# A change to a kernel

A Trainium2 kernel in Tile. Each change is traced through the code before it is run; then its result is given, and at the end why.

## The inputs

From the reference program:

~~~python
D_MODEL = 1024
BATCH = 1
SEQ = 512
DEPTH = 2
N_MIXERS = 2
SB_HEADS = 16
SB_HEAD_DIM = D_MODEL // SB_HEADS
SB_BLOCK = 128
RET_HEADS = 4
RET_QK_DIM = D_MODEL // RET_HEADS
RET_V_DIM = 2 * D_MODEL // RET_HEADS
RET_CHUNK = 128
ROPE_BASE = 10000.0
MLP_HIDDEN = 4 * D_MODEL
RMS_EPS = 1e-6
GN_EPS = 1e-6
N_SB_LAYERS = (DEPTH + N_MIXERS - 1) // N_MIXERS
N_RET_LAYERS = DEPTH // N_MIXERS
F32 = jnp.float32
DEPTH_2 = 1
CHUNK = 64
EPS = 1e-6
ATT_HEADS = 8
ATT_KV_HEADS = 2
ATT_HEAD_DIM = 64
IDX_HEADS = 8
IDX_HEAD_DIM = 64
TOPK_MAX = 256
Q_BLOCK = 128
MLSTM_HEADS = 4
MLSTM_QK_DIM = 64
MLSTM_V_DIM = 128
CONV_WIDTH = 4
MIX_A = ATT_HEADS * ATT_HEAD_DIM
MIX_B = MLSTM_HEADS * MLSTM_V_DIM
D_FF = 2816
D_IN = sum(SPLIT_WIDTHS)
_drawn_inputs = setup_inputs
def setup_inputs(seed=0):
    out = dict(first_inputs(seed))
    for name, value in second_inputs(seed + 1).items():
        if name != "x":
            out[name + "_2"] = value
    return out
def setup_inputs(seed=0):
    import zlib
    import numpy as np
    out = dict(_drawn_inputs(seed))
    spreads = {}
    factors = {'ffn1_norm_2': 5.055,
     'mix_norm_2': 3.714,
     'q_norm_2': 27.159,
     'k_norm_2': 27.619,
     'idx_k_norm_2': 26.335,
     'conv_b_2': 5.229,
     'b_i_2': 200.0,
     'b_f_2': 39.256,
     'm_head_norm_2': 47.407,
     'ffn2_norm_2': 21.759}
    for name, (base, spread) in spreads.items():
        noise = np.random.default_rng([zlib.crc32(name.encode()), seed]).standard_normal(out[name].shape)
        drawn = base * np.exp(spread * noise) if base else spread * noise
        out[name] = __import__('jax').numpy.asarray(drawn.astype(out[name].dtype))
    for name, factor in factors.items():
        out[name] = (out[name] * factor).astype(out[name].dtype)
    return out
~~~

## The kernel

This version passes the check below. Parts that the changes do not touch are left out, as marked.

~~~python
import math
import numpy as np
import concourse.bass as bass
from concourse import mybir
F32 = mybir.dt.float32
F32R = mybir.dt.float32r
I32 = mybir.dt.int32
BF16 = mybir.dt.bfloat16
AF = mybir.ActivationFunctionType
ALU = mybir.AluOpType
AX = mybir.AxisListType
S = 512
D = 1024
KT = 8
EPS = 1e-6
TOPK = min(256, S // 4)
# ... lines 17 to 23 stand in the diff
LAG = 4
N1 = 6
N2 = 10
ZB = 1
V1 = 4
OL = 1
FR = 0.5
PVD = 3
HL = 6
AH = 0
GP = 3
C1 = 8
C2 = 4
ML = 2
AT = 2
ZT = 1
S1 = 16
S2 = 18
GAS = 1
C0 = 2
G1 = 2
FIRST = [(0, 512), (512, 1024), (1024, 2048)]
MO = 2
WARM = 6
AHEAD = 2
WAHEAD = 5
WT = 2
GC = 2
CHUNKS = {
    "C": [(3, 256, 0, 256), (2, 256, 256, 512)],
    "B": [(1, 128, 0, 384)],
    "A": [(0, 0, 0, 512)],
}
WIDTH = {"A": 512, "B": 384, "C": 512}
FRONT = {"A": 0, "B": 0, "C": 128}
class Pair:
    def __init__(self, hi, lo):
        self.hi, self.lo = hi, lo
    def __getitem__(self, k):
        return Pair(self.hi[k], self.lo[k])
WOPS = [("11", "b11"), ("S1", "t1"), ("S2", "t2"), ("12", "b21"), ("S3", "t3"), ("S4", "b22"), ("22", "t4")]
# ... lines 65 to 71 stand in the diff
        self.n = 0
        self.pos = 0
        self.raw_at = 0
        self.prep_at = 0
        self.raws = {}
        self.sums = {}
        self.whi = {}
        self.wraw = set()
        self.ready = {}
        self.uid = 0
        self.stop_at = None
    def h(self, dt=F32, p=128, n=512):
        return self.hp.tile([p, n], dt, name="h", tag="h")
    def hpair(self, p=128, n=512):
        return Pair(self.h(F32R, p, n), self.h(F32R, p, n))
    def col(self, n=4, p=128):
        return self.sp.tile([p, n], F32, name="c", tag="c")
    def ps(self, tag, p=128, n=512):
        return self.pp.tile([p, n], F32, name="ps_" + tag, tag=tag, bufs={"m": 3, "z": 4, "o": 1}[tag])
    def const(self, name, shape, dt=F32):
        return self.cp.tile(shape, dt, name=name, tag=name)
    def mm3(self, ps, lhs, rhs, first, last, skip=False):
        mm = self.nc.tensor.matmul
        mm(ps, lhs.hi, rhs.lo, start=first, stop=False, skip_group_check=skip)
        mm(ps, lhs.lo, rhs.hi, start=False, stop=False, skip_group_check=skip)
        mm(ps, lhs.hi, rhs.hi, start=False, stop=last, skip_group_check=skip)
    def mm2(self, ps, stack, rhs, first, last):
        mm = self.nc.tensor.matmul
        mm(ps, stack, rhs.lo, start=first, stop=False)
        mm(ps, stack, rhs.hi, start=False, stop=last)
    def stack(self, f, scale=None):
        nc = self.nc
        out = []
        for b in range(2):
            t = self.h(F32R)
            a = slice(64 * b, 64 * b + 64)
            o = slice(64 - 64 * b, 128 - 64 * b)
            if scale is None:
                nc.scalar.activation(t[a], f[a], AF.Copy)
                nc.vector.tensor_tensor(t[o], f[a], t[a].bitcast(F32), ALU.subtract)
            else:
                nc.scalar.activation(t[a], f[a], AF.Copy, scale=scale[a])
                nc.vector.scalar_tensor_tensor(t[o], f[a], scale[a], t[a].bitcast(F32), ALU.mult, ALU.subtract)
            out.append(t)
        return out
    def doubled(self, f):
        nc = self.nc
        out = []
        for b in range(2):
            t, lo = self.h(F32R), self.h(F32R)
            a = slice(64 * b, 64 * b + 64)
            o = slice(64 - 64 * b, 128 - 64 * b)
            nc.gpsimd.memset(lo[o].bitcast(F32), 0.0)
            nc.scalar.activation(t[a], f[a], AF.Copy)
            nc.vector.tensor_tensor(lo[a], f[a], t[a].bitcast(F32), ALU.subtract)
            nc.vector.tensor_copy(t[o], t[a])
            out.append(Pair(t, lo))
        return out
    def split(self, x):
        p = self.hpair(n=x.shape[-1])
        self.nc.scalar.activation(p.hi, x, AF.Copy)
        self.nc.vector.tensor_tensor(p.lo, x, p.hi.bitcast(F32), ALU.subtract)
        return p
    def panels(self, name, idxs, wino=False):
        for i in idxs:
            k = len(self.seq)
            self.seq.append((name, i))
            if wino:
                self.wraw.add(k)
                for x in range(7):
                    self.subs.append((name, k, x, None))
                continue
            w = self.d[name].shape[2]
            n = 1 if w <= 1024 else 2
            for q in range(n):
                self.subs.append((name, k, q * (w // n), w // n))
    def load_ahead(self, upto):
        while self.raw_at < min(upto, len(self.seq)):
            name, i = self.seq[self.raw_at]
            src = self.d[name]
            t = self.wp.tile([128, src.shape[2]], F32, name="raw", tag="raw", bufs=RAWS)
# ... lines 153 to 168 left out
    def prep(self, ahead=AHEAD):
# ... lines 170 to 188 left out
        hi = self.wp.tile([128, w], F32R, name="whi", tag="whi", bufs=HALVES)
        lo = self.wp.tile([128, w], F32R, name="wlo", tag="wlo", bufs=HALVES)
# ... lines 191 to 196 left out
    def w_src(self, n):
        name, k, x, _ = self.subs[n]
        key = WOPS[x][0]
        if key[0] == "S":
# ... lines 201 to 203 left out
    def w_sum(self, n):
        if n >= len(self.subs) or self.subs[n][3] is not None:
            return
        _, k, x, _ = self.subs[n]
# ... lines 208 to 213 left out
    def w_hi(self, n):
# ... lines 215 to 218 left out
        t = self.wp.tile([128, 1024], F32R, name=tag, tag=tag, bufs=HALVES)
# ... lines 220 to 236 left out
    def w_banks(self, any512):
        out = [self.ps("z") for _ in range(4)]
# ... lines 239 to 263 left out
    def w_unit(self, name, T, banks, done):
# ... lines 265 to 283 left out
        for x, (dst, (_, y)) in enumerate(zip((a, p, b, a, c, b, c), WOPS)):
# ... lines 285 to 304 left out
    def g_tokens_turn(self, name, X, done):
        w = [self.next(name) for _ in range(4)]
# ... lines 307 to 321 left out
    def atom(self):
        self.n += 1
        while self.pend and self.pend[0][0] <= self.n:
            _, f, a = self.pend.pop(0)
# ... lines 326 to 328 left out
    def flush(self):
        while self.pend:
            _, f, a = self.pend.pop(0)
            f(*a)
    def weave(self, main, chains=()):
        n = 0
        for _ in main:
# ... lines 336 to 340 left out
    def rsqrt_col(self, v):
# ... lines 342 to 347 left out
        for _ in range(3):
# ... lines 349 to 361 left out
    def sumsq(self, box, m, x, scale=1.0):
# ... lines 363 to 369 left out
        while len(box) > (1 if m == KT - 1 else 2):
# ... lines 371 to 434 left out
    def mlp(self, layer, hh, X, box, nxt):
# ... lines 436 to 473 left out
        def main():
            for grp in range(4):
                for m in range(0, 8, 2):
                    if grp == 0 and m < 2 * GC:
# ... lines 478 to 480 left out
                        if m == 2 * GC - 2:
                            for _ in ops:
# ... lines 483 to 492 left out
    def sb(self, nxt):
# ... lines 494 to 497 left out
        for kt in range(KT):
# ... lines 499 to 502 left out
        for kt in range(KT):
# ... lines 504 to 506 left out
        hh = [None] * KT
# ... lines 508 to 512 left out
        def v_done(hf):
            def done(tt, ps):
                vs = [self.h(F32R) for _ in range(2)]
# ... lines 516 to 553 left out
        def filler():
# ... lines 555 to 558 left out
            for m in range(KT):
# ... lines 560 to 571 left out
        def pump(n):
            for _ in range(n):
# ... lines 574 to 703 left out
    def ret(self, hh, X, box, nxt, lift):
# ... lines 705 to 719 left out
        def rotate(h, which, p1, p2, sign=1.0):
            f = 1.0 if which == 0 else 1.0 / 16
            ts = [self.h() for _ in range(4)]
# ... lines 723 to 817 left out
        def out(pair):
            W = [Y[2 * pair + x, et] for x in range(2) for et in range(4)]
            for m in range(8):
                for x in range(m, min(m + 2, 8)):
                    if hh[x] is None:
                        hh[x] = self.h()
                        nc.sync.dma_start(out=hh[x], in_=self.spill[x])
# ... lines 825 to 844 left out
        def drain(c):
            for _ in c[0]:
                pass
        self.weave(proj(0), [[ops, WT]])
        for _ in ops:
            pass
        self.flush()
        for m in range(8):
            nc.sync.dma_start(out=self.spill[m], in_=hh[m])
# ... lines 854 to 868 left out
    def ffn(self, which, hh, X, st, nxt, lift, after=lambda: None):
# ... lines 870 to 905 left out
        def main():
            for gi, grp in enumerate((range(0, 8), range(8, 16), range(16, 22))):
                for i in grp:
                    if i < GC:
# ... lines 910 to 913 left out
                        if i == GC - 1:
                            for _ in ops:
# ... lines 916 to 959 left out
    def mixer(self, hh, X, box, nxt):
# ... lines 961 to 1085 left out
        SQ = [self.h() for _ in range(4)]
# ... lines 1087 to 1106 left out
        YA = [self.h() for _ in range(4)]
# ... lines 1108 to 1123 left out
        for _ in mls[0]:
# ... lines 1125 to 1128 left out
        for _ in att[0]:
# ... lines 1130 to 1141 left out
        def seg5():
            w = [self.next("pa"), self.next("pa")]
            pss = [self.ps("m") for _ in range(3)]
# ... lines 1145 to 1180 left out
    def select(self, IQ, IK, late, BIAS):
# ... lines 1182 to 1200 left out
        for tb in (1, 2, 3):
# ... lines 1202 to 1204 left out
            for r in range(TOPK // 8):
                m = self.sp.tile([128, 8], F32, name="m8", tag="m8", bufs=4)
# ... lines 1207 to 1212 left out
    def attend_all(self, AQ, KD, AV, BIAS, YA, choose, st):
# ... lines 1214 to 1217 left out
        for tb in range(4):
# ... lines 1219 to 1223 left out
            for g in range(2):
# ... lines 1225 to 1230 left out
                for _ in prev:
                    yield
                prev = self.attend_values(tb, g, P, AV, YA)
        for _ in prev:
# ... lines 1235 to 1277 left out
    def gates(self, gw, fgx, out):
# ... lines 1279 to 1281 left out
        I = self.h()
# ... lines 1283 to 1320 left out
        for sb in range(4):
            row = v3(u)[:, sb]
            for tb in range(sb, 4):
                if tb > sb:
                    nr = self.hp.tile([4, 128], F32, name="urow", tag="urow", bufs=6)
# ... lines 1326 to 1418 left out
        def norm(h, r):
            num = NUM[h][0]
            rs = self.ps("o")
            self.spread(rs, lambda tt: r[:, 4 * tt + h:4 * tt + h + 1].to_broadcast([128, 128]))
            nc.vector.scalar_tensor_tensor(num, num, self.mhead[:, h:h + 1], rs, ALU.mult, ALU.mult)
            nc.vector.scalar_tensor_tensor(num, SO[h], 1.0, num, ALU.add, ALU.mult)
            YB[h] = self.split(num)
        for i in range(17):
            if i < 12:
                h, ch = items[i]
                if ch == "A":
                    spread_m(h)
                    yield
                weights(h, ch)
                yield
            if 1 <= i <= 12:
                products(*items[i - 1])
                yield
            if 3 <= i and i % 3 == 0 and i // 3 <= 4:
                values(i // 3 - 1)
                yield
            if 4 <= i and i % 3 == 1 and i // 3 <= 4:
                sums(i // 3 - 1)
                yield
        yield
        yield
        pd = columns(DEN)
        pq = columns(SQ)
        yield
        r = scales(pd, pq)
        yield
        yield
        while 3 not in SO:
            yield
        for h in range(4):
            norm(h, r)
            yield
    def build(self):
        nc = self.nc
        P = self.panels
        P("sbv", range(2))
        P("sbqk", range(V1 + 1))
        P("sbv", range(2, 4))
        P("sbqk", range(V1 + 1, 8))
        P("sbo", [0, 1])
        P("sbp", [0, 1])
        def mlp(l):
            for g in range(4):
                for i in range(g * 4, g * 4 + 4):
                    P(f"up{l}", [i], i >= GC)
                P(f"dn{l}", range(g * 4, g * 4 + 4))
        def ffn(w):
            for g in range(2):
                for i in range(g * 8, g * 8 + 8):
                    P(f"gu{w}", [i], i >= GC)
                P(f"fd{w}", range(g * 4, g * 4 + 4))
            P(f"gu{w}", range(16, 22), True)
            P(f"fe{w}", range(4))
        mlp(0)
        for h in range(4):
            P("retqk", [2 * h, 2 * h + 1], h > 0)
            P("retv", [2 * h, 2 * h + 1])
            P("retg", [2 * h, 2 * h + 1], True)
            if h >= 2:
                P("reto", range((h - 2) * 4, (h - 2) * 4 + 4))
        mlp(1)
        ffn(1)
        P("small", [0])
        P("iq", [0, 1])
        P("mx", [0, 1])
        P("mv", [0, 1])
        P("mo", range(MO // 2))
        P("ga", range(G1 // 2))
        P("mqk", [0])
        P("mo", range(MO // 2, 2))
        P("akv", [0])
        P("aq", [0, 1])
        P("ga", range(G1 // 2, 4))
        P("gb", range(4))
        P("pb", range(2))
# ... lines 1499 to 1505 stand in the diff
        for kt in range(KT):
            if kt in (1, 2, 4):
                w, src = self.first.pop(0)
                nc.sync.dma_start(out=w, in_=src)
            nc.sync.dma_start(out=self.xraw[kt // 4][:, kt % 4 * 512:kt % 4 * 512 + 512], in_=self.d["xT"][kt])
        ps = self.ps("o")
        for _ in range(WARM):
            nc.tensor.matmul(ps[:, 0:128], self.ident, self.xraw[0][:, 0:128], start=True, stop=True)
        self.identr = self.const("identr", [128, 128], F32R)
        nc.vector.tensor_copy(self.identr, self.ident)
        self.qg = self.const("qg", [128, 1])
        nc.vector.tensor_scalar(self.qg, self.g("qn", 0), 0.125, None, ALU.mult)
        self.mhead = self.const("mhead", [128, 4])
        nc.vector.tensor_scalar(self.mhead, self.gains[:, GAINS["mhead"]:GAINS["mhead"] + 4], 0.5, None, ALU.mult)
        self.gg = self.const("gg", [128, 8])
        for k in range(8):
            nc.vector.tensor_tensor(self.gg[:, k:k + 1], self.g("fin", k), self.g("f1", k), ALU.mult)
        box, box2 = [None], [None]
        def ready(gain, X, hh=None):
            def f(m, h):
                self.sumsq(box, m, h)
                X.append(self.gain_in(h, self.g(gain, m)))
            return f if hh is None else lambda m: f(m, hh[m])
        stop = self.stop_at
        X = []
        hh = self.sb(ready("mlp0", X))
        if stop == "sb":
            return hh
        X, Y = [], X
        self.mlp(0, hh, Y, box, ready("mix1", X, hh))
        if stop == "mlp0":
            return hh
        X, Y = [], X
        self.ret(hh, Y, box, ready("mlp1", X, hh), lambda k: self.lifted(hh[k], self.g("mix1", k)))
        if stop == "ret":
            return hh
        X, Y = [], X
        def both(m):
            self.sumsq(box, m, hh[m])
            self.sumsq(box2, m, hh[m], scale=self.g("fin", m))
            X.append(self.gain_in(hh[m], self.gg[:, m:m + 1]))
        self.mlp(1, hh, Y, box, both)
        st = {}
        def two_norms():
            r1 = st["r1"] = self.rstd_col(box)
            w = self.col()
            nc.vector.tensor_tensor(w, r1, r1, ALU.mult)
            nc.vector.scalar_tensor_tensor(w, self.mean_sq(box2), 1.0 / D, w, ALU.mult, ALU.mult)
            nc.vector.tensor_scalar(w, w, EPS, None, ALU.add)
            rr = st["rr"] = self.rsqrt_col(w)
            nc.vector.tensor_tensor(rr, rr, r1, ALU.mult)
        def spread_r():
            st["R"] = self.bcast(st["rr"])
        def residual():
            R1 = self.bcast(st["r1"])
            def one(kt):
                nc.vector.scalar_tensor_tensor(hh[kt], hh[kt], self.g("fin", kt), R1, ALU.mult, ALU.mult)
            for kt in range(KT):
                self.later(one, kt, lag=6 * kt + 6)
        self.later(two_norms, lag=N1)
        self.later(spread_r, lag=N2)
        X, Y = [], X
        self.ffn(1, hh, Y, st, ready("mixn", X, hh), lambda k: self.lifted(hh[k], self.gg[:, k:k + 1]), residual)
        if stop == "ffn1":
            return hh
        X, Y = [], X
        self.mixer(hh, Y, box, ready("f2", X, hh))
        if stop in ("mix", "dbg"):
            return hh
        st = {}
        self.norm_soon(st, box)
        self.ffn(2, hh, X, st, lambda m: nc.sync.dma_start(out=self.out[m], in_=hh[m]),
                 lambda k: self.lifted(hh[k], self.g("f2", k)))
        return None
GAINS = {}
_n = 0
for _name, _w in (("mix0", 8), ("mix1", 8), ("mlp0", 8), ("mlp1", 8), ("fin", 8), ("f1", 8), ("mixn", 8), ("f2", 8),
                  ("qn", 1), ("kn", 1), ("idxk", 1), ("convb", 4), ("convw", 16), ("mhead", 4), ("bi", 1), ("bf", 1)):
    GAINS[_name] = _n
    _n += _w
# ... lines 1586 to 1595 left out
def layout(x, w_sb_in, w_sb_out, w_ret_in, w_ret_out, g_mix, g_mlp, w_mlp_up, w_mlp_down, g_final,
           ffn1_norm_2, ffn1_w_gate_2, ffn1_w_up_2, ffn1_w_down_2, mix_norm_2, w_in_2, q_norm_2,
           k_norm_2, idx_k_norm_2, conv_w_2, conv_b_2, w_mq_2, w_mk_2, b_i_2, b_f_2, m_head_norm_2,
           w_proj_a_2, w_proj_b_2, w_out_2, ffn2_norm_2, ffn2_w_gate_2, ffn2_w_up_2, ffn2_w_down_2):
    f = np.float32
    d = {}
    d["xT"] = x[0].T.reshape(8, 128, S)
    def full(w, kt=8):
        u = _units(w, kt)
        return _pair(u.reshape(-1, 128, kt * 128))
    def woven(a, b):
        ua, ub = _units(a)[0], _units(b)[0]
        return _pair(np.stack([ua, ub], axis=1).reshape(-1, 128, 1024))
    def quarter(w):
        return _pair(_pair(_units(w, 4).reshape(-1, 128, 512)))
    def apart(w):
        return w.reshape(8, 128, -1)[[0, 2, 4, 6, 1, 3, 5, 7]].reshape(1024, -1)
    w = w_sb_in[0]
    d["sbqk"] = woven(w[:, :1024], w[:, 1024:2048])
    d["sbv"] = _tok(w[:, 2048:])
    d["sbo"] = quarter(w_sb_out[0][:512])
    d["sbp"] = np.concatenate([_pair(_pair(_pair(_units(w_sb_out[0][r:r + 256], 2)[0]))) for r in (512, 768)])
    for l in range(2):
        d[f"up{l}"] = full(apart(w_mlp_up[l]))
        d[f"dn{l}"] = full(w_mlp_down[l])
    w = w_ret_in[0]
    qk = np.concatenate([w[:, :1024].reshape(1024, 4, 256), w[:, 1024:2048].reshape(1024, 4, 256)], axis=2)
    d["retqk"] = full(apart(qk.reshape(1024, 2048)))
    d["retv"] = _tok(w[:, 2048:4096])
    d["retg"] = full(apart(w[:, 4096:]))
    d["reto"] = full(w_ret_out[0])
    for i, (wg, wu, wd) in ((1, (ffn1_w_gate_2[0], ffn1_w_up_2[0], ffn1_w_down_2[0])),
                            (2, (ffn2_w_gate_2[0], ffn2_w_up_2[0], ffn2_w_down_2[0]))):
        d[f"gu{i}"] = woven(apart(wg), apart(wu))
        d[f"fd{i}"] = full(wd[:2048])
        d[f"fe{i}"] = full(wd[2048:], 6)
    w = w_in_2[0]
    small = np.zeros((1024, 128), f)
    small[:, 0:64] = w[:, 1280:1344]
    small[:, 64:68] = w[:, 2376:2380]
    small[:, 68:76] = w[:, 1344:1352]
    small[:, 96:100] = w[:, 2380:2384]
    d["small"] = _units(small)[0]
    d["iq"] = full(w[:, 768:1280])
    d["akv"] = full(w[:, 512:768])
    d["aq"] = full(w[:, 0:512])
    d["mx"] = full(w[:, 1352:1864])
    d["mv"] = _tok(w[:, 1864:2376])
    d["mo"] = full(w[:, 2384:2896])
    d["ga"] = full(w[:, 2896:3920])
    d["gb"] = full(w[:, 3920:4944])
    mqk = [np.concatenate([m[h] for m in ((w_mq_2[0], w_mk_2[0]) if h % 2 == 0 else (w_mk_2[0], w_mq_2[0]))], axis=1) for h in range(4)]
    d["mqk"] = np.concatenate(mqk, axis=1).reshape(1, 128, 512)
    d["pa"], d["pb"] = quarter(w_proj_a_2[0]), quarter(w_proj_b_2[0])
    d["wo"] = full(w_out_2[0])
    g = np.zeros((128, NGAIN), f)
    def put(name, a):
        a = np.asarray(a)
        g[:a.shape[0], GAINS[name]:GAINS[name] + a.shape[1]] = a
    for name, vec in (("mix0", g_mix[0]), ("mix1", g_mix[1]), ("mlp0", g_mlp[0]), ("mlp1", g_mlp[1]), ("fin", g_final),
                      ("f1", ffn1_norm_2[0]), ("mixn", mix_norm_2[0]), ("f2", ffn2_norm_2[0]),
                      ("convb", conv_b_2[0]), ("mhead", m_head_norm_2[0])):
        put(name, vec.reshape(-1, 128).T)
    for name, vec in (("qn", q_norm_2[0]), ("kn", k_norm_2[0]), ("idxk", idx_k_norm_2[0])):
        put(name, np.concatenate([vec, vec]).reshape(128, 1))
    put("convw", conv_w_2[0].reshape(4, 4, 128).transpose(2, 1, 0).reshape(128, 16))
    put("bi", b_i_2[0].reshape(4, 1))
    put("bf", b_f_2[0].reshape(4, 1))
    d["gains"] = g
    d["ident"] = np.eye(128, dtype=f)
    d["onehot"] = np.repeat(np.eye(4, dtype=f), 128, axis=1)
    inv = (f(1.0) / (f(10000.0) ** np.linspace(0.0, 1.0, 128, dtype=f))).astype(f)
    ang = (inv[:, None] * np.arange(S, dtype=f)[None, :]).astype(f).astype(np.float64)
    d["rot"] = np.stack([np.cos(ang), np.sin(ang)]).astype(f)
    rel = np.arange(S)[None, :] - np.arange(128)[:, None]
    lg = np.log1p(-np.exp2(-5.0 - np.arange(4.0)))
    d["decay"] = np.stack([np.where(rel >= 0, np.exp(l * np.maximum(rel, 0)), 0.0) for l in lg]).astype(f)
    return {k: np.ascontiguousarray(a) for k, a in d.items()}
def trace(tc, d, out, stop=None, manual=False):
    import contextlib
# ... lines 1676 to 1682 stand in the diff
        b.stop_at = stop
        hh = b.build()
        if hh:
            for m in range(KT):
                tc.nc.sync.dma_start(out=out[m], in_=hh[m])
def kernel(**inputs):
    import concourse.bacc as bacc
    import concourse.tile as tile
    from concourse.bass_utils import run_bass_kernel_spmd
    arrays = layout(**{k: np.asarray(v) for k, v in inputs.items()})
    nc = bacc.Bacc("TRN2", target_bir_lowering=False, num_devices=1)
    d = {k: nc.dram_tensor(k, a.shape, mybir.dt.from_np(a.dtype), kind="ExternalInput").ap() for k, a in arrays.items()}
    out = nc.dram_tensor("outT", (8, 128, S), F32, kind="ExternalOutput").ap()
    with tile.TileContext(nc) as tc:
        trace(tc, d, out)
    r = run_bass_kernel_spmd(nc, [arrays], core_ids=[0])
    got = r.results[0]["outT"]
    return np.ascontiguousarray(np.asarray(got).reshape(D, S).T)[None]
~~~

## The check

Each version is built for the chip and then run in the instruction-level simulator with its race detector on. The run must end, and the outputs must be finite and agree with the reference within bounds. A version can fail by a data race, a semaphore race, a deadlock, NaN or inf, wrong values, a read of memory that it has not written, or a refusal by the build. The simulator fills memory that was never written with NaN and refuses most reads of bytes that still belong to an earlier tile. Tile gives a tile its slot at its first write; tiles of one tag take their slots in the order in which the code first writes them, while other ready work may be reordered; a deadlock over slots is found when the kernel is built.

## Change 1, to the kernel above

~~~diff
--- before.py
+++ after.py
@@ -17,7 +17,7 @@
 NEG = -3.0e38
 DROP = -3.3e38
 FAR = -1.0e30
-HEAP = 73
+HEAP = 74
 HALVES = 4
 RAWS = 2
 DEPTH = 2
@@ -65,7 +65,7 @@
 class Builder:
     def __init__(self, tc, d, out, pools):
         self.tc, self.nc, self.d, self.out = tc, tc.nc, d, out
-        self.cp, self.wp, self.hp, self.sp, self.pp = pools
+        self.cp, self.wp, self.hp, self.sp, self.pp, self.dp = pools
         self.seq = []
         self.subs = []
         self.pend = []
@@ -1499,7 +1499,7 @@
         P("pa", range(2))
         P("wo", range(4))
         ffn(2)
-        self.spill = nc.dram_tensor("spill", (8, 128, S), F32, kind="Internal").ap()
+        self.spill = [self.dp.tile([128, S], F32, name="spill", tag="spill") for _ in range(KT)]
         self.setup()
         self.xraw = [self.wp.tile([128, 2048], F32, name="raw", tag="raw", bufs=RAWS) for _ in range(2)]
         self.load_ahead(1)
@@ -1676,7 +1676,7 @@
     with contextlib.ExitStack() as st:
         pool = lambda name, **kw: st.enter_context(tc.tile_pool(name=name, **kw))
         pools = (pool("const", bufs=1), pool("weights", bufs=2), pool("heap", bufs=HEAP), pool("small", bufs=24),
-                 pool("psum", bufs=1, space=bass.MemoryType.PSUM))
+                 pool("psum", bufs=1, space=bass.MemoryType.PSUM), pool("dram", bufs=KT, space=bass.MemoryType.DRAM))
         if manual:
             st.enter_context(tc.manual_schedule())
         b = Builder(tc, d, out, pools)
~~~

### Trace

1. The hunks in order.
   - `HEAP` goes from 73 to 74, so the heap pool's default depth gains one `[128, 512]` F32 slot of 2048 bytes per partition.
   - `Builder.__init__` unpacks a sixth pool, `self.dp`.
   - `self.spill` changes from one `(8, 128, S)` Internal DRAM tensor to a list of eight `[128, S]` F32 tiles of tag "spill".
   - `trace` adds a DRAM pool with `bufs=KT`.

2. Unpacking: the tuple now holds const, weights, heap, small, psum and dram, in that order. The left side reads `self.cp, self.wp, self.hp, self.sp, self.pp, self.dp`. Six names meet six values, and `self.pp` still receives PSUM. `build` creates the tiles after `__init__`, so `self.dp` exists.

3. Shapes: formerly `self.spill[m]` was the `[128, 512]` slice m of a 3-D tensor. Now it is list element m, a `[128, 512]` tile. The write is `nc.sync.dma_start(out=self.spill[m], in_=hh[m])` and the read is `nc.sync.dma_start(out=hh[x], in_=self.spill[x])`. Both sides are F32 with 128 rows of 2048 bytes. Whole tiles without `[:]` are already DMA operands here, as `hh[m]` is, so the operand form is familiar. A plain copy without a cast is legal on the sync queue.

4. The spill tag: can one of its tiles wait for another? The tag is requested for `range(KT)`, eight tiles, and the pool has `bufs=KT`. The loop over m writes each of the eight tiles once. No tile has to wait for another's release, so the printed uses form no slot cycle. Creation early in `build` takes no slot.

5. Write before read: could a reload see unwritten DRAM? In `ret`, the eight writes stand after `self.flush()` and before the `out` calls that reload. For pair 0, m = 0 visits x = 0 and 1, m = 3 visits 3 and 4, and m = 7 visits 7 only. Each x reloads when `hh[x] is None`. Every index 0..7 was written under the same list element.

6. Order of those DMAs: both are on the sync queue, which by itself does not order the reload behind the store. The Trainium skill's DMA page says that a DMA reading what an earlier DMA wrote must wait for its completion semaphore. The bytes are now a pool tile whose read-after-write is tracked per tile, and the wait is generated from that dependency. The source side is tracked too: reuse of a heap slot behind `hh[m]` waits for the spill's read of it. Hence no unordered access remains in the printed pair.

7. The lines that set `hh` to None and any further use of `spill` between 854 and 868 are left out. A second write to a live tile would be a tracked dependency, whereas an index beyond 7 would have failed before also.

8. Heap order: does one more slot create a deadlock? Tiles of tag "h" are first written in the same sequence. With 74 slots, the n-th tile waits for an earlier set of releases than with 73. Waits only relax. Extra overlap is still guarded by tile dependencies.

9. SBUF bytes per partition that can be formed:
   - Heap "h": 74 × 2048 = 151552; "urow": 6 × 512 = 3072.
   - "raw": 2 × 8192 = 16384; "whi" and "wlo": 2 × 4 × 4096 = 32768.
   - Small: 24 × 128 + 4 × 32 = 3200.
   - Constants: `ident` and `identr` 1024, gains 93 × 4 padded to 384, and `qg`, `mhead`, `gg` 96, giving 1504.

   The sum is 151552 + 3072 + 16384 + 32768 + 3200 + 1504 = 208480. Against about 208 KiB, about 4,300 bytes remain. The constants in `setup`, and whatever tag `w_sum` uses, are left out, so the true total cannot be formed. The increase is 2048 bytes, and the printed parts do not exceed the limit. DRAM tiles take no SBUF.

10. Values: the same F32 bits go out and return, and no arithmetic, PSUM tag or matmul flag is altered. The pool depth alters no value.

11. Weighing: the riskiest new access is the reload of `self.spill[x]` after its store, closed by eight separately tracked tiles. The remaining danger is a build refusal if unseen constants take over about 4,300 bytes. No printed line shows that. The forecast is that the version will pass.

Verdict before the run: it passes the check (chance of passing: 77 in 100).

### Result

The version passed the check. It also gave the right result on a Trainium2 chip.

## Why change 1 passed

A near version deadlocked:

~~~text
DeadlockException: Deadlock detected!
Tile h_8974 (needed by I-8975, InstActivation from kernel.py::799) is waiting for a slot of tag 'h' (without tag= or offset=, a tile's tag is its name) of pool 'heap' (bufs=72); all of that tag's slots are held by h_6142, h_6143, h_6180, h_6181, h_6221, h_6222, h_6260, h_6261, h_6301, h_6302, h_6340, h_6341, h_6381, h_6382, h_6408, h_6409, h_6418, h_6419, h_6479, h_6480, h_6481, h_6482, h_6505, h_6535, h_6536, h_6537, h_6538, h_6602, h_6603, h_6604, h_6605, h_6649, h_6650, h_6651, h_6652, h_7718, h_7719, h_7723, h_7724, h_7728, h_7729, h_7733, h_7734, h_8519, h_8520, h_8534, h_8535, h_8570, h_ [cut]
[cut]
~~~

From that version to this one:

~~~diff
--- before.py
+++ after.py
@@ -18,5 +18,5 @@
 DROP = -3.3e38
 FAR = -1.0e30
-HEAP = 72
+HEAP = 74
 HALVES = 4
 RAWS = 2
@@ -66,5 +66,5 @@
     def __init__(self, tc, d, out, pools):
         self.tc, self.nc, self.d, self.out = tc, tc.nc, d, out
-        self.cp, self.wp, self.hp, self.sp, self.pp = pools
+        self.cp, self.wp, self.hp, self.sp, self.pp, self.dp = pools
         self.seq = []
         self.subs = []
@@ -1500,5 +1500,5 @@
         P("wo", range(4))
         ffn(2)
-        self.spill = nc.dram_tensor("spill", (8, 128, S), F32, kind="Internal").ap()
+        self.spill = [self.dp.tile([128, S], F32, name="spill", tag="spill") for _ in range(KT)]
         self.setup()
         self.xraw = [self.wp.tile([128, 2048], F32, name="raw", tag="raw", bufs=RAWS) for _ in range(2)]
@@ -1677,5 +1677,5 @@
         pool = lambda name, **kw: st.enter_context(tc.tile_pool(name=name, **kw))
         pools = (pool("const", bufs=1), pool("weights", bufs=2), pool("heap", bufs=HEAP), pool("small", bufs=24),
-                 pool("psum", bufs=1, space=bass.MemoryType.PSUM))
+                 pool("psum", bufs=1, space=bass.MemoryType.PSUM), pool("dram", bufs=KT, space=bass.MemoryType.DRAM))
         if manual:
             st.enter_context(tc.manual_schedule())
~~~

The easiest place to break was the heap's slot count. The near version had `HEAP = 72` and the build stopped: tile h_8974, needed by I-8975, waited for a slot of tag 'h' (bufs=72) while "all of that tag's slots are held". The passing kernel before the change has 73 with the same `nc.dram_tensor("spill", ...)` as the near version, so the slot count alone separates those two. Here `HEAP = 74` leaves two slots more than the refused depth. By the stated rule, tiles of one tag take slots in code order at first write, so added slots only move each wait to earlier releases. The holder list is cut, so which holder closes the cycle is not shown.

The new spill adds no slot cycle of its own in the printed lines: none of the eight tiles of tag "spill" waits for a release. `self.spill[m]` is stored from `hh[m]` and `self.spill[x]` is reloaded under the same list index. The Trainium skill's DMA page says a dependent DMA must wait for the first one's completion semaphore; Tile derives that wait from the tile's recorded accesses. Whether 73 slots suffice with this spill pool was not run.

The trace in hindsight. The forecast was right. Step 8 decided it: more slots of tag "h" only relax waits; steps 4 to 6 closed the new spill tiles. The sum in step 9 recounts to 208480 bytes, with about 4,300 left of about 208 KiB. Step 7, the constants and tags in step 9, and the place of the `out` calls in step 5 rested on left-out lines. The result settles the open doubt: the build found space at 74 slots. The trace could not know how near the limit lay; the near version shows that 72 deadlocks.

To carry over. When a change alters a pool's depth or moves a spill into pool tiles, check that the shared tag keeps at least the depth known to build and that the added bytes fit.
